# A change to a kernel

A Trainium2 kernel in raw Bass. Each change is traced through the code before it is run; then its result is given, and at the end why.

## The inputs

From the reference program:

~~~python
D_MODEL = 1024
BATCH = 1
SEQ = 256
DEPTH = 2
CHUNK = 64
Q_BLOCK = 128
N_MIXERS = 2
ATTN_HEADS = 8
ATTN_HEAD_DIM = D_MODEL // (2 * ATTN_HEADS)
ALIBI_MAX_BIAS = 8.0
MLSTM_INNER = 2 * D_MODEL
MLSTM_HEADS = 4
MLSTM_HEAD_DIM = MLSTM_INNER // MLSTM_HEADS
MLSTM_CONV = 4
QKV_BLOCK = 4
FFN_DENSE = ((8 * D_MODEL // 3 + 127) // 128) * 128
N_EXPERTS = 8
TOP_K = 2
FFN_EXPERT = 7 * D_MODEL // 2
N_ATTN_LAYERS = (DEPTH + 1) // 2
N_MLSTM_LAYERS = DEPTH // 2
NORM_EPS = 1e-6
kernel_name = 'hybrid_diffattn_mlstm_moe_trunk'
_drawn_inputs = setup_inputs
def setup_inputs(seed: int = 0) -> dict:
    key = jax.random.key(seed)
    ks = jax.random.split(key, 32)
    f32 = jnp.float32
    D, NA, NM = D_MODEL, N_ATTN_LAYERS, N_MLSTM_LAYERS
    DI, NH, DA = MLSTM_INNER, MLSTM_HEADS, ATTN_HEAD_DIM
    G = DI // QKV_BLOCK
    def nrm(k, shape, scale):
        return jax.random.normal(k, shape, f32) * scale
    b_gate = jnp.concatenate([nrm(ks[19], (NM, NH), 0.1),
                              jnp.linspace(3.0, 6.0, NH, dtype=f32)[None, :] + nrm(ks[20], (NM, NH), 0.1)], axis=-1)
    return {
        'x': nrm(ks[0], (BATCH, SEQ, D), 1.0),
        'c': nrm(ks[1], (BATCH, D), 1.0),
        'mod_w': nrm(ks[2], (DEPTH, D, 6 * D), D ** -0.5),
        'mod_b': nrm(ks[3], (DEPTH, 6 * D), 0.02),
        'norm_g': 1.0 + nrm(ks[4], (DEPTH, 4, D), 0.05),
        'attn_w_in': nrm(ks[5], (NA, D, 3 * D), D ** -0.5),
        'attn_w_out': nrm(ks[6], (NA, D, D), D ** -0.5),
        'attn_lambda': nrm(ks[7], (NA, 4, DA), 0.1),
        'attn_subln': 1.0 + nrm(ks[8], (NA, 2 * DA), 0.05),
        'ffn_w_gate': nrm(ks[9], (NA, D, FFN_DENSE), D ** -0.5),
        'ffn_w_up': nrm(ks[10], (NA, D, FFN_DENSE), D ** -0.5),
        'ffn_w_down': nrm(ks[11], (NA, FFN_DENSE, D), FFN_DENSE ** -0.5),
        'mlstm_w_in': nrm(ks[12], (NM, D, 2 * DI), D ** -0.5),
        'mlstm_conv_w': nrm(ks[13], (NM, MLSTM_CONV, DI), MLSTM_CONV ** -0.5),
        'mlstm_conv_b': nrm(ks[14], (NM, DI), 0.02),
        'mlstm_w_q': nrm(ks[15], (NM, G, QKV_BLOCK, QKV_BLOCK), QKV_BLOCK ** -0.5),
        'mlstm_w_k': nrm(ks[16], (NM, G, QKV_BLOCK, QKV_BLOCK), QKV_BLOCK ** -0.5),
        'mlstm_w_v': nrm(ks[17], (NM, G, QKV_BLOCK, QKV_BLOCK), QKV_BLOCK ** -0.5),
        'mlstm_w_gate': nrm(ks[18], (NM, 3 * DI, 2 * NH), (3 * DI) ** -0.5),
        'mlstm_b_gate': b_gate,
        'mlstm_skip': 1.0 + nrm(ks[21], (NM, DI), 0.05),
        'mlstm_norm': 1.0 + nrm(ks[22], (NM, DI), 0.05),
        'mlstm_w_out': nrm(ks[23], (NM, DI, D), DI ** -0.5),
        'moe_w_router': nrm(ks[24], (NM, D, N_EXPERTS), D ** -0.5),
        'moe_b_router': nrm(ks[25], (NM, N_EXPERTS), 0.01),
        'moe_w_gate': nrm(ks[26], (NM, N_EXPERTS, D, FFN_EXPERT), D ** -0.5),
        'moe_w_up': nrm(ks[27], (NM, N_EXPERTS, D, FFN_EXPERT), D ** -0.5),
        'moe_w_down': nrm(ks[28], (NM, N_EXPERTS, FFN_EXPERT, D), FFN_EXPERT ** -0.5),
    }
def setup_inputs(seed=0):
    import zlib
    import numpy as np
    out = dict(_drawn_inputs(seed))
    spreads = {}
    factors = {}
    for name, (base, spread) in spreads.items():
        noise = np.random.default_rng([zlib.crc32(name.encode()), seed]).standard_normal(out[name].shape)
        drawn = base * np.exp(spread * noise) if base else spread * noise
        out[name] = __import__('jax').numpy.asarray(drawn.astype(out[name].dtype))
    for name, factor in factors.items():
        out[name] = (out[name] * factor).astype(out[name].dtype)
    return out
~~~

## The kernel

This version passes the check below. Parts that the changes do not touch are left out, as marked.

~~~python
# ... lines 1 to 3 stand in the diff
ALU = mybir.AluOpType
ACT = mybir.ActivationFunctionType
F32 = mybir.dt.float32
I32 = mybir.dt.int32
U32 = mybir.dt.uint32
AX_X = mybir.AxisListType.X
P = 128
D = 1024
KT = D // P
S = 256
TT = S // P
# ... lines 15 to 22 left out
E = 8
FE = 7 * D // 2
# ... lines 25 to 32 left out
SLOTS = 7
SLOT = 4096
WC = 512
DK = SLOT // D
DOWN_CHUNKS = [2, 2, 2, 4, 4, 4, 4]
UB = 4
# ... lines 39 to 56 left out
PLAN = chunk_plan()
NPRE = len(PLAN)
EC = 3 * FE // WC
assert NPRE % SLOTS == 0 and EC % SLOTS == 0
PRE_USES = NPRE // SLOTS
# ... lines 62 to 69 left out
    return FILLS["cell"] + (6 * h - 2 if h else 0) + 3
EJ = FE // WC
FIRST = E - 1
RANKS = [0] + [(i + 1) // 2 if i % 2 else E - i // 2 for i in range(1, E)]
# ... lines 74 to 79 stand in the diff
    def next(self, k=1):
        self.n += k
        return self.n
def trunk(nc, a, out):
    with ExitStack() as ctx:
        def sb(name, shape, dt=F32):
            return ctx.enter_context(nc.sbuf_tensor(name, shape, dt))
        def sem(name):
            return ctx.enter_context(nc.semaphore(name))
# ... lines 89 to 93 left out
        scratch = flat_h[:, D:2 * D]
        ident = sb("ident", [P, P])
# ... lines 96 to 99 left out
        slot_iota = sb("slot_iota", [P, S])
# ... lines 101 to 104 left out
        modc = sb("modc", [P, 2, 48])
        mul_c = sb("mul_c", [P, 4, KT])
# ... lines 107 to 147 left out
        counts = sb("counts", [P, E], I32)
        order_e = sb("order_e", [P, E + 1], I32)
        rank_at = sb("rank_at", [P, E])
        per_e = sb("per_e", [P, E, 6])
        cur = sb("cur", [P, 6])
        arena = sb("arena", [P, 17712])
        at = [0]
        def area(n, first=None):
            if first is not None:
                at[0] = first
            at[0] += n
            assert at[0] <= 17712, at[0]
            return arena[:, at[0] - n:at[0]]
        xn = area(2048, 0).rearrange("p (t d) -> p t d", t=TT)
# ... lines 162 to 191 left out
        eh = area(ET * S).rearrange("p (k s) -> p k s", k=ET)
        ye = area(TT * D).rearrange("p (t d) -> p t d", t=TT)
        hx = ye
        y_sum = area(TT * D).rearrange("p (t d) -> p t d", t=TT)
        scat = area(TT * S).rearrange("p (t s) -> p t s", t=TT)
        sel = area(TT * S).rearrange("p (t s) -> p t s", t=TT)
        selw = area(TT * S).rearrange("p (t s) -> p t s", t=TT)
        pairs = area(2 * E * E).rearrange("p (b i e) -> p b i e", b=2, i=E)
        keys = area(E)
# ... lines 201 to 206 stand in the diff
        conv_b = lambda t: vecs[:, cA + 64 + t:cA + 65 + t]
        skip = lambda t: vecs[:, cA + 80 + t:cA + 81 + t]
        norm_m = lambda t: vecs[:, cA + 96 + t:cA + 97 + t]
# ... lines 210 to 219 left out
        landed = [sem(f"landed{s}") for s in range(SLOTS)]
        pe_read = sem("pe_read")
        freed = sem("freed")
# ... lines 223 to 271 left out
        sel_ready = sem("sel_ready")
        scat_full = sem("scat_full")
        scat_ready = sem("scat_ready")
        ye_ready = sem("ye_ready")
# ... lines 276 to 281 stand in the diff
            return xm[:, MK * h:MK * (h + 1), PAD:PAD + S]
        def head_weights(h):
            k = k_in[:, MK * h:MK * (h + 1), :].rearrange("p k s -> p (k s)")
            return k[:, 0:384], k[:, 384:768]
# ... lines 286 to 295 left out
        def slot_up(s, n=WC):
            return ring[:, s, 0:KT * n].rearrange("p (k n) -> p k n", n=n)
        def slot_down(s, k=DK):
            return ring[:, s, 0:k * D].rearrange("p (k n) -> p k n", n=D)
        order = {(m, f): i for i, (m, f, n, r) in enumerate(PLAN)}
# ... lines 301 to 319 left out
        def wait_chunk(eng, i):
            eng.wait_ge(landed[i % SLOTS], 16 * (i // SLOTS + 1))
        def expert_chunk(sp, e, c):
            s = c % SLOTS
            n_up = 2 * (FE // WC)
            if c < n_up:
                w = a["moe_w_gate"] if c % 2 == 0 else a["moe_w_up"]
                src = w[0][e].rearrange("(k p) n -> p k n", p=P)[:, :, (c // 2) * WC:(c // 2 + 1) * WC]
                sp.dma_start(slot_up(s), src).then_inc(landed[s], 16)
            else:
# ... lines 330 to 335 stand in the diff
            sp.dma_start(rows[0:8, 1, :], a["c"][0].rearrange("(t p) -> t p", p=P)).then_inc(rows_loaded, 16)
            sp.dma_start(rows[8:72, 1, :], a["norm_g"].rearrange("l i (t p) -> (l i t) p", p=P)).then_inc(rows_loaded, 16)
            sp.dma_start(rows[72:73, 1, :], a["attn_subln"]).then_inc(rows_loaded, 16)
            sp.dma_start(rows[0:96, 2, :], a["mod_b"].rearrange("l (t p) -> (l t) p", p=P)).then_inc(rows_loaded, 16)
            sp.dma_start(rows[0:64, 0, :], cw.rearrange("j (t p) -> (j t) p", p=P)).then_inc(rows_loaded, 16)
            sp.dma_start(rows[64:80, 0, :], a["mlstm_conv_b"][0].rearrange("(t p) -> t p", p=P)).then_inc(rows_loaded, 16)
            sp.dma_start(rows[80:96, 0, :], a["mlstm_skip"][0].rearrange("(t p) -> t p", p=P)).then_inc(rows_loaded, 16)
            sp.dma_start(rows[96:112, 0, :], a["mlstm_norm"][0].rearrange("(t p) -> t p", p=P)).then_inc(rows_loaded, 16)
            sp.dma_start(x[:], a["x"][0].rearrange("(t p) d -> p t d", p=P)).then_inc(x_loaded, 16)
            for i, (m, f, n, r) in enumerate(PLAN):
                if i >= SLOTS:
                    sp.wait_ge(*read_by[i - SLOTS])
                dst = slot_down(i % SLOTS, n) if m in ("attn_out", "down", "mlstm_out") else slot_up(i % SLOTS, n)
                sp.dma_start(dst, weights(m, f, n)).then_inc(landed[i % SLOTS], 16)
            for c in range(EC):
# ... lines 351 to 361 stand in the diff
            sp.wait_ge(stored, 16 * TT)
        def pool_program(pool):
            steps = Count()
            powers = Count()
# ... lines 366 to 401 left out
            def power(src, dst, width):
                pool.wait_ge(var_ready, powers.next())
                pool.tensor_tensor(dst, src, exponent[:, 0:width], ALU.pow).then_inc(rstd_ready, 1)
# ... lines 405 to 431 left out
        def act_program(act):
# ... lines 433 to 509 left out
            for ft in range(FT):
                act.wait_ge(u_full, u + ft + 1)
                act.activation(hid[:, ft, :], ps[:, (u + ft) % UB, 0:S], ACT.Silu).then_inc(silu_ready, 1)
# ... lines 513 to 521 left out
            for h in range(MH):
# ... lines 523 to 528 left out
                act.activation(z_in(h), z_in(h), ACT.Silu).then_inc(silu_ready, 1)
# ... lines 530 to 534 left out
            act.nop().then_inc(silu_moe, 2)
            act.nop().then_inc(turn_free, 2)
            def expert(e, width):
                tiles, sw = shape_of(width)
                act.wait_ge(scat_full, e + 1)
                act.activation(scat[:, 0:tiles, :],
                               ps[:, 4, 0:tiles * S].rearrange("p (t s) -> p t s", t=tiles), ACT.Copy).then_inc(scat_ready, 1)
                if tiles == 1:
                    for j in range(EJ + 1):
                        if j < EJ:
                            act.wait_ge(step_full, step_count(e, j))
                            if j >= 2:
                                act.wait_ge(turn_full, step_count(e, j - 2))
                            act.activation(hx[0:width, j % 2, 0:WC], ps[0:width, 2 * (j % 2)], ACT.Silu).then_inc(silu_moe, STEP)
                        if j:
                            m = j - 1
                            act.wait_ge(turn_full, step_count(e, m))
                            act.activation(eh[:, STEP * m:STEP * j, 0:width],
                                           ps[:, 6 + m % 2].rearrange("p (c s) -> p c s", c=STEP)[:, :, 0:width],
                                           ACT.Copy).then_inc(turn_free, STEP)
                else:
                    for ft in range(ET):
                        act.wait_ge(step_full, ft_count(e, ft))
                        act.activation(eh[:, ft, 0:width], ps[:, ft % UB, 0:width], ACT.Silu).then_inc(silu_moe, 1)
                    act.nop().then_inc(turn_free, ET)
                act.wait_ge(freed, e * EC + (SLOTS + EC))
                for st in range(tiles):
                    for n in range(tiles):
                        r = second_half(sw[st]) if n else slice(0, sw[st])
# ... lines 564 to 584 stand in the diff
                    return
                half = len(wider) // 2
                with eng.If(n > wider[half - 1]):
                    choose(wider[half:])
                    eng.nop()
                with eng.Else():
                    choose(wider[:half])
                    eng.nop()
            with eng.If(n > widths[0]):
                choose(widths[1:])
                eng.nop()
            with eng.Else():
                body(e, widths[0])
                eng.nop()
        def pe_program(pe):
            u = Count()
            reads = Count()
            def bank():
                n = u.next()
                if n > UB:
                    pe.wait_ge(u_free, n - UB)
# ... lines 606 to 643 left out
            def transposes(src, ready, before):
                fills = [bank() for _ in range(KT // 2)]
# ... lines 646 to 660 left out
            def project(matrix, chunks, lhs, free):
                pe.wait_ge(t_free, free)
                last = chunks[-1][0] + chunks[-1][1] - 1
# ... lines 664 to 724 left out
            def turn(h):
                pe.wait_ge(a_ready, h + 1)
                if h >= 2:
                    pe.wait_ge(aT_ready, h - 1)
                for i in range(3):
                    ins = pe.transpose(ps[:, 4 + h % 2, i * P:(i + 1) * P], probs[:, h % 2, 0, i * P:(i + 1) * P], ident[:])
                ins.then_inc(aT_full, 1)
# ... lines 732 to 757 left out
            for j in range(6):
                n = min(WC, FF - j * WC)
                ig, iu = chunk("gate", j * WC), chunk("up", j * WC)
                wg, wu = slot_up(ig % SLOTS, n), slot_up(iu % SLOTS, n)
# ... lines 762 to 884 left out
            def expert(e, width):
                tiles, sw = shape_of(width)
                wide = max(width, P)
                def arrived(c):
                    pe.wait_ge(landed[c % SLOTS], e * (16 * EC // SLOTS) + 16 * (PRE_USES + c // SLOTS + 1))
# ... lines 890 to 904 left out
                def step(j):
                    arrived(2 * j)
                    arrived(2 * j + 1)
                    if j >= 2:
                        pe.wait_ge(hx_ready, step_count(e, j - 2))
                    wg, wu = slot_up((2 * j) % SLOTS), slot_up((2 * j + 1) % SLOTS)
                    b = 2 * (j % 2)
                    low = second_half(width)
                    for k in range(KT):
                        if j == 0 and k >= KT // 2 and k % 2 == 0:
                            pe.wait_ge(xg_ready, e * (KT // 2) + (k // 2 + 1))
                        x_k = xg[:, k, 0:width]
                        pe.matmul(ps[0:width, b], x_k, wg[:, k, :], start=(k == 0), stop=(k == KT - 1))
                        ins = pe.matmul(ps[low, b + 1], x_k, wu[:, k, :], start=(k == 0), stop=(k == KT - 1))
                    ins.then_inc(step_full, STEP)
                def turn(j, chunks_read):
                    pe.wait_ge(hx_ready, step_count(e, j))
                    if j >= 2:
                        pe.wait_ge(turn_free, step_count(e, j - 2))
                    for c in range(STEP):
                        ins = pe.transpose(ps[:, 6 + j % 2, c * P:(c + 1) * P], hx[:, j % 2, c * P:(c + 1) * P], ident[:])
                        if c == 0 and chunks_read:
                            ins.then_inc(freed, chunks_read)
                    ins.then_inc(turn_full, STEP)
                def hidden_tile(ft):
# ... lines 930 to 935 left out
                    for half in range(2):
                        w = slot_up((2 * j + half) % SLOTS)
                        dst = ps[:, ft % UB, half * S:half * S + width]
                        for k in range(KT):
# ... lines 940 to 942 left out
                            if half == 0 and k == 0 and c == 0 and j:
                                ins.then_inc(freed, 2)
                    ins.then_inc(step_full, 1)
                def down(j):
                    c = 2 * EJ + j
                    arrived(c)
                    if tiles == 1:
                        pe.wait_ge(turn_free, step_count(e, j))
                    else:
                        pe.wait_ge(hx_ready, step_count(e, j))
                    w = slot_down(c % SLOTS)
                    for st in range(tiles):
                        for k in range(DK):
                            ft = DK * j + k
                            for n in range(2):
                                r = second_half(sw[st]) if n else slice(0, sw[st])
                                ins = pe.matmul(ps[r, 4 + 2 * st + n], eh[:, ft, st * P:st * P + sw[st]],
                                                w[:, k, n * 512:(n + 1) * 512], start=(ft == 0), stop=(ft == ET - 1))
                                if tiles == 2 and ft == st == n == 0:
                                    ins.then_inc(freed, 2)
                    ins.then_inc(freed, 1)
# ... lines 964 to 971 left out
                else:
                    for ft in range(ET):
                        hidden_tile(ft)
                    pe.nop().then_inc(turn_full, ET)
# ... lines 976 to 981 left out
                for t in range(TT):
                    for n in range(2):
                        for st in range(tiles):
                            ins = pe.matmul(ps[:, 4 + 2 * t + n], scat[0:sw[st], st, t * P:(t + 1) * P],
                                            ye[0:sw[st], st, n * 512:(n + 1) * 512], start=(st == 0), stop=(st == tiles - 1))
                ins.then_inc(spread, 1)
            pe.wait_ge(u_free, u.n)
# ... lines 989 to 996 stand in the diff
            powers = Count()
            xs = Count()
            sums = Count()
# ... lines 1000 to 1021 left out
            def modulation(n, first, last):
# ... lines 1023 to 1027 left out
                turned = ps[:, 6, 0:P].rearrange("p (i j) -> p j i", i=4)[:, first:last]
                dve.tensor_tensor(c(modc), turned, c(mod_b), ALU.add).then_inc(t_free, 1)
# ... lines 1030 to 1032 left out
            def variance(t):
                dve.wait_ge(sq_ready, sums.next())
                dve.tensor_scalar(var[:, t:t + 1], sq_sum[:, t:t + 1], 1.0 / D, EPS, ALU.mult, ALU.add).then_inc(var_ready, 1)
# ... lines 1036 to 1161 left out
            for j in range(6):
                n = min(WC, FF - j * WC)
                for c in range(n // P):
                    ft = 4 * j + c
# ... lines 1166 to 1311 left out
            index, chosen, weight, pick = rt[:, :, 5], rt[:, :, 6], rt[:, :, 7], rt[:, :, 8]
# ... lines 1313 to 1357 left out
            dve.tensor_copy(counts[:], placed[:, 0])
            dve.memset(order_e[:, E:E + 1], 0)
            dve.tensor_copy(order_e[:, 0:E], placed[:, 1]).then_inc(counts_ready, 1)
            gate_diagonals(3)
            gate_rows()
            dve.memset(y_sum, 0.0).then_inc(y_added, 1)
            dve.memset(ye, 0.0).then_inc(hx_ready, 2)
# ... lines 1365 to 1371 stand in the diff
                    dve.tensor_scalar(sel[:, t], slot_iota[:], cur[:, t:t + 1], cur[:, 2 + t:3 + t], ALU.is_equal, ALU.mult)
# ... lines 1373 to 1379 stand in the diff
                    for j in range(2):
                        k = 2 * i + j
                        ins = dve.tensor_scalar(xg[:, k, 0:width], ps[:, i, j * S:j * S + width], mul_c[:, 3, k:k + 1],
                                                modc[:, 1, 24 + k:25 + k], ALU.mult, ALU.add)
                    ins.then_inc(xg_ready, 1)
                if tiles == 1:
                    for j in range(EJ):
                        dve.wait_ge(silu_moe, step_count(e, j))
                        dve.tensor_tensor(hx[0:width, j % 2, 0:WC], hx[0:width, j % 2, 0:WC],
                                          ps[second_half(width), 2 * (j % 2) + 1], ALU.mult).then_inc(hx_ready, STEP)
                else:
                    for ft in range(ET):
                        dve.wait_ge(silu_moe, ft_count(e, ft))
# ... lines 1393 to 1399 stand in the diff
                else:
                    dve.nop().then_inc(half_ready, 1)
                dve.wait_ge(y_added, e + 1)
                dve.wait_ge(spread, e + 1)
                for t in range(TT):
                    for c in range(2):
                        r = slice(c * 512, (c + 1) * 512)
# ... lines 1407 to 1414 stand in the diff
                add_output(y_sum[:, t], t, powers.n - 1 + t, False)
        silu_moe = sem("silu_moe")
        gather_full = sem("gather_full")
# ... lines 1418 to 1458 left out
~~~

## The check

Each version is built for the chip and then run in the instruction-level simulator with its race detector on. The run must end, and the outputs must be finite and agree with the reference within bounds. A version can fail by a data race, a semaphore race, a deadlock, NaN or inf, wrong values, a read of memory that it has not written, or a refusal by the build. The simulator fills memory that was never written with NaN and refuses most reads of bytes that still belong to an earlier tile.

## Change 1, to the kernel above

~~~diff
--- before.py
+++ after.py
@@ -1,3 +1,4 @@
+from collections import namedtuple
 from contextlib import ExitStack
 import concourse.bass as bass
 from concourse import mybir
@@ -74,6 +75,38 @@
 STEP = WC // P
 WIDTHS = [P // 2] + list(range(P, S + 1, 16))
 COARSE = [P // 2, P, P + P // 2, S]
+LOOP_WIDTHS = [P // 2] + list(range(P, S + 1, 32))
+HALF = P // 2
+THIRD = RANKS.index(3)
+GROUPS = [[RANKS.index(r) for r in places] for places in ([1, 3, 5, 7], [2, 4, 6])]
+WIDE_WIDTHS = list(range(P, S + 1, 16))
+Unit = namedtuple("Unit", "member round wide fill fills turn down downs")
+def plan_groups():
+    fill = turn = down = 0
+    plans = []
+    for places in GROUPS:
+        units = []
+        for r in range(EJ):
+            for i in range(len(places)):
+                wide = i == 0
+                units.append(Unit(i, r, wide, fill, STEP if wide else 1, turn, down, STEP if wide else 1))
+                fill += units[-1].fills
+                down += units[-1].downs
+                turn += 0 if wide else 1
+        plans.append(units)
+    return plans
+UNITS = plan_groups()
+def group_order(g):
+    n = len(UNITS[g])
+    order = []
+    for s in range(n + 2):
+        if s < n:
+            order += [(s, 0), (s, 1)]
+        if s >= 2:
+            order.append((s - 2, 2))
+    return order
+GROUP_BASE = [EC, EC * (1 + len(GROUPS[0]))]
+GROUP_CHUNK = [{part: GROUP_BASE[g] + i for i, part in enumerate(group_order(g))} for g in range(2)]
 class Count:
     def __init__(self, start=0):
         self.n = start
@@ -201,6 +234,20 @@
         ranks = area(E)
         placed = area(2 * E).rearrange("p (b e) -> p b e", b=2)
         bn6 = sb("bn6", [P, TT, 6])
+        picked = sb("picked", [P, 2, 4, 6])
+        xq = area(KT * 448, 2048).rearrange("p (k s) -> p k s", k=KT)
+        ehw = area(STEP * S).rearrange("p (k s) -> p k s", k=STEP)
+        hn = area(2 * WC).rearrange("p (b n) -> p b n", b=2)
+        ehn = area(2 * STEP * HALF).rearrange("p (b k s) -> p b k s", b=2, k=STEP)
+        ytw = area(KT * S)
+        yn = area(3 * WC).rearrange("p (i n) -> p i n", i=3)
+        scat_w = area(TT * S).rearrange("p (t s) -> p t s", t=TT)
+        scat_n = area(3 * S).rearrange("p (i s) -> p i s", i=3)
+        assert at[0] <= 13312
+        yw = xq.rearrange("p k s -> p (k s)")[:, 0:TT * D].rearrange("p (t d) -> p t d", t=TT)
+        selw_w = ytw[:, 0:TT * S].rearrange("p (t s) -> p t s", t=TT)
+        selw_n = ytw[:, TT * S:TT * S + TT * 3 * P].rearrange("p (t i s) -> p t i s", t=TT, i=3)
+        sel_g = scratch[:, 0:TT * 448].rearrange("p (t s) -> p t s", t=TT)
         ps = ctx.enter_context(nc.psum_tensor("ps", [P, 8, 512], F32))
         cA, cB, cC = 0, P, 2 * P
         conv_w = lambda j, t: vecs[:, cA + j * IT + t:cA + j * IT + t + 1]
@@ -276,6 +323,26 @@
         spread = sem("spread")
         y_added = sem("y_added")
         stored = sem("stored")
+        group_picked = sem("group_picked")
+        group_sel = sem("group_sel")
+        group_gathered = sem("group_gathered")
+        group_x = sem("group_x")
+        group_selw = sem("group_selw")
+        group_turned = sem("group_turned")
+        group_scat = sem("group_scat")
+        filled = sem("filled")
+        silued = sem("silued")
+        mulled = sem("mulled")
+        turned = sem("turned")
+        copied = sem("copied")
+        down_full = sem("down_full")
+        added = sem("added")
+        y_turned = sem("y_turned")
+        yw_act = sem("yw_act")
+        yw_dve = sem("yw_dve")
+        group_spread = sem("group_spread")
+        group_added = sem("group_added")
+        moe_done = sem("moe_done")
         def y_banks(t):
             return ps[:, 4 + 2 * t:6 + 2 * t].rearrange("p b n -> p (b n)")
         def z_in(h):
@@ -330,6 +397,15 @@
                 j = c - n_up
                 src = a["moe_w_down"][0][e].rearrange("(k p) n -> p k n", p=P)[:, j * DK:(j + 1) * DK, :]
                 sp.dma_start(slot_down(s), src).then_inc(landed[s], 16)
+        def group_chunk(sp, e, r, part, c):
+            s = c % SLOTS
+            if part < 2:
+                w = a["moe_w_up"] if part else a["moe_w_gate"]
+                src = w[0][e].rearrange("(k p) n -> p k n", p=P)[:, :, r * WC:(r + 1) * WC]
+                sp.dma_start(slot_up(s), src).then_inc(landed[s], 16)
+            else:
+                src = a["moe_w_down"][0][e].rearrange("(k p) n -> p k n", p=P)[:, r * DK:(r + 1) * DK, :]
+                sp.dma_start(slot_down(s), src).then_inc(landed[s], 16)
         def sp_program(sp):
             sp.wait_ge(rows_clear, 1)
             cw = a["mlstm_conv_w"][0]
@@ -351,11 +427,22 @@
                 sp.wait_ge(freed, c + 1)
                 expert_chunk(sp, FIRST, c)
             sp.wait_ge(counts_ready, 1)
-            with sp.Fori(1, E) as i:
-                e = sp.value_load(order_e[0:1, bass.ds(i, 1)], min_val=0, max_val=E - 1)
-                for c in range(EC):
-                    sp.wait_ge(freed, i * EC + (c + 1))
-                    expert_chunk(sp, e, c)
+            third = sp.value_load(counts[0:1, THIRD:THIRD + 1], min_val=0, max_val=S)
+            with sp.If(third > HALF):
+                with sp.Fori(1, E) as i:
+                    e = sp.value_load(order_e[0:1, bass.ds(i, 1)], min_val=0, max_val=E - 1)
+                    for c in range(EC):
+                        sp.wait_ge(freed, i * EC + (c + 1))
+                        expert_chunk(sp, e, c)
+                sp.nop()
+            with sp.Else():
+                for g, places in enumerate(GROUPS):
+                    members = [sp.value_load(order_e[0:1, p:p + 1], min_val=0, max_val=E - 1) for p in places]
+                    for u, part in group_order(g):
+                        c = GROUP_CHUNK[g][(u, part)]
+                        sp.wait_ge(freed, c + 1)
+                        group_chunk(sp, members[UNITS[g][u].member], UNITS[g][u].round, part, c)
+                sp.nop()
             for t in range(TT):
                 sp.wait_ge(x_new, 3 * TT + t + 1)
                 sp.dma_start(out[0, t * P:(t + 1) * P, :], x[:, t]).then_inc(stored, 16)
@@ -564,21 +651,71 @@
                         src = ps[r, 4 + 2 * st + n]
                         ins = act.activation(ye[0:sw[st], st, n * 512:(n + 1) * 512], src, ACT.Copy)
                 ins.then_inc(ye_ready, 1)
-            with act.Fori(0, E) as e:
-                by_width(act, e, expert, COARSE)
-            act.wait_ge(y_added, 1 + E)
+            def group(g):
+                units = UNITS[g]
+                n = len(units)
+                def hidden(u):
+                    if u.wide:
+                        for ft in range(STEP):
+                            act.wait_ge(filled, u.fill + ft + 1)
+                            if ft == 0 and u.round:
+                                last = units[n // EJ * (u.round - 1)]
+                                act.wait_ge(down_full, last.down + last.downs)
+                            act.activation(ehw[:, ft], ps[:, (u.fill + ft) % UB, 0:S], ACT.Silu).then_inc(silued, 1)
+                    else:
+                        act.wait_ge(filled, u.fill + 1)
+                        if u.turn >= 2:
+                            act.wait_ge(turned, u.turn - 1)
+                        act.activation(hn[0:HALF, u.turn % 2], ps[0:HALF, u.fill % UB], ACT.Silu).then_inc(silued, 1)
+                def turned_hidden(u):
+                    act.wait_ge(turned, u.turn + 1)
+                    earlier = [v for v in units if not v.wide and v.turn == u.turn - 2]
+                    for v in earlier:
+                        act.wait_ge(down_full, v.down + v.downs)
+                    act.activation(ehn[:, u.turn % 2].rearrange("p k s -> p (k s)"), ps[:, 6 + u.turn % 2, 0:STEP * HALF],
+                                   ACT.Copy).then_inc(copied, 1)
+                for s in range(n + 1):
+                    if s < n:
+                        hidden(units[s])
+                    if s == 0:
+                        act.wait_ge(group_turned, g + 1)
+                        act.activation(scat_w, ps[:, 4].rearrange("p (t s) -> p t s", t=TT), ACT.Copy)
+                        narrow = len(GROUPS[g]) - 1
+                        act.activation(scat_n[:, 0:2], ps[:, 5].rearrange("p (i s) -> p i s", i=2), ACT.Copy)\
+                            .then_inc(group_scat, 1 if narrow > 2 else 2)
+                        if narrow > 2:
+                            act.activation(scat_n[:, 2], ps[:, 6, 0:S], ACT.Copy).then_inc(group_scat, 1)
+                    if s and not units[s - 1].wide:
+                        turned_hidden(units[s - 1])
+                for st in range(TT):
+                    act.wait_ge(y_turned, 4 * g + 2 * st + 1)
+                    act.activation(yw[:, st, 0:512], ps[:, 2 * st], ACT.Copy).then_inc(yw_act, 1)
+            by_width(act, 0, lambda e, width: expert(0, width), COARSE)
+            third = act.value_load(counts[0:1, THIRD:THIRD + 1], min_val=0, max_val=S)
+            with act.If(third > HALF):
+                with act.Fori(1, E) as e:
+                    by_width(act, e, expert, COARSE)
+                act.nop()
+            with act.Else():
+                for g in range(2):
+                    group(g)
+                act.nop()
+            act.wait_ge(moe_done, 1)
             for t in range(TT):
                 act.activation(xn[:, t], y_sum[:, t], ACT.Square, accum_out=sq_sum[:, t:t + 1]).then_inc(sq_ready, 1)
         def shape_of(width):
             return (width + P - 1) // P, [min(width - t, P) for t in range(0, width, P)]
         def second_half(sw):
             return slice(P // 2, P // 2 + sw) if sw <= P // 2 else slice(0, sw)
+        def down_banks(g, s):
+            return (0, 1, 2, 3) if UNITS[g][s + 1].turn % 2 else (0, 1, 3, 2)
         def ft_count(e, ft):
             return e * ET + (2 + ft + 1)
         def step_count(e, j):
             return ft_count(e, STEP * j + STEP - 1)
         def by_width(eng, e, body, widths):
-            n = eng.value_load(counts[0:1, bass.ds(e, 1)], min_val=0, max_val=S)
+            n = eng.value_load(counts[0:1, e:e + 1] if isinstance(e, int) else counts[0:1, bass.ds(e, 1)],
+                               min_val=0, max_val=S)
             def choose(wider):
                 if len(wider) == 1:
                     body(e, wider[0])
@@ -989,8 +1126,183 @@
             pe.nop().then_inc(step_full, 2)
             pe.nop().then_inc(turn_full, 2)
             pe.wait_ge(counts_ready, 1)
-            with pe.Fori(0, E) as e:
-                by_width(pe, e, expert, WIDTHS)
+            def group(g, w):
+                units = UNITS[g]
+                n = len(units)
+                narrow = len(GROUPS[g]) - 1
+                base = HALF * narrow
+                tiles, sw = shape_of(w)
+                owed = [0]
+                def arrived(s, part):
+                    c = GROUP_CHUNK[g][(s, part)]
+                    pe.wait_ge(landed[c % SLOTS], 16 * (PRE_USES + c // SLOTS + 1))
+                    return slot_up(c % SLOTS) if part < 2 else slot_down(c % SLOTS)
+                def free_owed(ins):
+                    if owed[0]:
+                        ins.then_inc(freed, owed[0])
+                        owed[0] = 0
+                def gather():
+                    pe.wait_ge(group_sel, g + 1)
+                    for k in range(KT):
+                        if k >= UB:
+                            pe.wait_ge(group_x, KT * g + k - UB + 1)
+                        for t in range(TT):
+                            ins = pe.matmul(ps[:, k % UB, 0:base + w], xn[:, t, k * P:(k + 1) * P], sel_g[:, t, 0:base + w],
+                                            start=(t == 0), stop=(t == TT - 1))
+                        ins.then_inc(group_gathered, 1)
+                def turn_selections():
+                    pe.wait_ge(group_selw, g + 1)
+                    if g:
+                        pe.wait_ge(group_added, g)
+                    else:
+                        pe.wait_ge(y_added, 2)
+                    for st in range(TT):
+                        for t in range(TT):
+                            ins = pe.transpose(ps[:, 4, st * S + t * P:st * S + (t + 1) * P],
+                                               selw_w[:, t, st * P:(st + 1) * P], ident[:])
+                            if st == t == 0:
+                                free_owed(ins)
+                    for i in range(narrow):
+                        for t in range(TT):
+                            ins = pe.transpose(ps[:, 5 + i // 2, (i % 2) * S + t * P:(i % 2) * S + (t + 1) * P],
+                                               selw_n[:, t, i], ident[:])
+                    ins.then_inc(group_turned, 1)
+                def step(s):
+                    u = units[s]
+                    wg, wu = arrived(s, 0), arrived(s, 1)
+                    if u.wide:
+                        for ft in range(STEP):
+                            if u.fill + ft >= UB:
+                                pe.wait_ge(mulled, u.fill + ft - UB + 1)
+                            for half, ws in enumerate((wg, wu)):
+                                dst = ps[:, (u.fill + ft) % UB, half * S:half * S + w]
+                                for k in range(KT):
+                                    if s == ft == half == 0:
+                                        pe.wait_ge(group_x, KT * g + max(k, u.fill % UB + UB) + 1)
+                                    ins = pe.matmul(dst, ws[:, k, ft * P:(ft + 1) * P], xq[:, k, base:base + w],
+                                                    start=(k == 0), stop=(k == KT - 1))
+                                    if ft == half == k == 0:
+                                        free_owed(ins)
+                            ins.then_inc(filled, 1)
+                    else:
+                        i = u.member - 1
+                        if u.fill >= UB:
+                            pe.wait_ge(mulled, u.fill - UB + 1)
+                        for k in range(KT):
+                            x_k = xq[:, k, HALF * i:HALF * (i + 1)]
+                            ins = pe.matmul(ps[0:HALF, u.fill % UB], x_k, wg[:, k, :], start=(k == 0), stop=(k == KT - 1))
+                            if k == 0:
+                                free_owed(ins)
+                            ins = pe.matmul(ps[HALF:P, u.fill % UB], x_k, wu[:, k, :], start=(k == 0), stop=(k == KT - 1))
+                        ins.then_inc(filled, 1)
+                    owed[0] += 2
+                def turn(s):
+                    u = units[s]
+                    pe.wait_ge(mulled, u.fill + 1)
+                    if u.turn >= 2:
+                        pe.wait_ge(copied, u.turn - 1)
+                    if s >= 2:
+                        pe.wait_ge(added, units[s - 2].down + units[s - 2].downs)
+                    pe.wait_ge(group_scat, 2 * (g + 1))
+                    for c in range(STEP):
+                        ins = pe.transpose(ps[:, 6 + u.turn % 2, c * HALF:(c + 1) * HALF],
+                                           hn[0:HALF, u.turn % 2, c * P:(c + 1) * P], ident[0:HALF, 0:HALF])
+                        if c == 0:
+                            free_owed(ins)
+                    ins.then_inc(turned, 1)
+                def down(s):
+                    u = units[s]
+                    wd = arrived(s, 2)
+                    if u.down:
+                        pe.wait_ge(added, u.down)
+                    if u.wide:
+                        pe.wait_ge(mulled, u.fill + u.fills)
+                        for b in down_banks(g, s):
+                            if b >= 2:
+                                pe.wait_ge(copied, units[s + 1].turn + (1 if b == down_banks(g, s)[-1] else 0))
+                            for half in range(2):
+                                dt = 2 * b + half
+                                for k in range(STEP):
+                                    ins = pe.matmul(ps[:, 4 + b, half * S:half * S + w], wd[:, k, dt * P:(dt + 1) * P],
+                                                    ehw[:, k, 0:w], start=(k == 0), stop=(k == STEP - 1))
+                                    if dt == k == 0:
+                                        free_owed(ins)
+                            ins.then_inc(down_full, 1)
+                    else:
+                        pe.wait_ge(copied, u.turn + 1)
+                        for k in range(STEP):
+                            for half in range(2):
+                                ins = pe.matmul(ps[half * HALF:(half + 1) * HALF, 4 + u.turn % 2], ehn[:, u.turn % 2, k],
+                                                wd[:, k, half * 512:(half + 1) * 512], start=(k == 0), stop=(k == STEP - 1))
+                                if k == half == 0:
+                                    free_owed(ins)
+                        ins.then_inc(down_full, 1)
+                    owed[0] += 1
+                def turn_wide_output():
+                    pe.wait_ge(mulled, units[-1].fill + units[-1].fills)
+                    last = units[n - 1 - narrow]
+                    pe.wait_ge(added, last.down + last.downs)
+                    for st in range(tiles):
+                        for dt in range(KT):
+                            b = 2 * st + dt // 4
+                            ins = pe.transpose(ps[0:sw[st], b, (dt % 4) * P:(dt % 4 + 1) * P],
+                                               ytw[:, dt * S + st * P:dt * S + st * P + sw[st]], ident[:])
+                            if st == dt == 0:
+                                free_owed(ins)
+                            if dt % 4 == 3:
+                                ins.then_inc(y_turned, 3 if tiles == 1 and dt == KT - 1 else 1)
+                def spread_outputs():
+                    pe.wait_ge(added, units[-1].down + units[-1].downs)
+                    for t in range(TT):
+                        for i in range(narrow):
+                            for half in range(2):
+                                r = slice(half * HALF, (half + 1) * HALF)
+                                pe.matmul(ps[:, 4 + 2 * t + half], scat_n[r, i, t * P:(t + 1) * P], yn[r, i],
+                                          start=(i == 0), stop=False)
+                    pe.wait_ge(yw_act, 2 * (g + 1))
+                    pe.wait_ge(yw_dve, 2 * (g + 1))
+                    for t in range(TT):
+                        for half in range(2):
+                            for st in range(tiles):
+                                ins = pe.matmul(ps[:, 4 + 2 * t + half], scat_w[0:sw[st], st, t * P:(t + 1) * P],
+                                                yw[0:sw[st], st, half * 512:(half + 1) * 512], start=False, stop=(st == tiles - 1))
+                    ins.then_inc(group_spread, 1)
+                gather()
+                for s in range(n + 2):
+                    if s < n:
+                        step(s)
+                    if s == 0:
+                        turn_selections()
+                    if 1 <= s <= n and not units[s - 1].wide:
+                        turn(s - 1)
+                    if s >= 2:
+                        down(s - 2)
+                turn_wide_output()
+                spread_outputs()
+            def by_wide_count(g):
+                n = pe.value_load(counts[0:1, GROUPS[g][0]:GROUPS[g][0] + 1], min_val=0, max_val=S)
+                def choose(wider):
+                    if len(wider) == 1:
+                        group(g, wider[0])
+                        return
+                    half = len(wider) // 2
+                    with pe.If(n > wider[half - 1]):
+                        choose(wider[half:])
+                        pe.nop()
+                    with pe.Else():
+                        choose(wider[:half])
+                        pe.nop()
+                choose(WIDE_WIDTHS)
+            by_width(pe, 0, lambda e, width: expert(0, width), WIDTHS)
+            third = pe.value_load(counts[0:1, THIRD:THIRD + 1], min_val=0, max_val=S)
+            with pe.If(third > HALF):
+                with pe.Fori(1, E) as e:
+                    by_width(pe, e, expert, LOOP_WIDTHS)
+                pe.nop()
+            with pe.Else():
+                for g in range(2):
+                    by_wide_count(g)
+                pe.nop()
         def dve_program(dve):
             steps = Count()
             u = Count()
@@ -1365,7 +1677,8 @@
             dve.wait_ge(counts_ready, 1)
             assert u.n == FILLS["moe"], u.n
             def select(e):
-                which = dve.value_load(order_e[0:1, bass.ds(e, 1)], min_val=0, max_val=E - 1)
+                which = dve.value_load(order_e[0:1, e:e + 1] if isinstance(e, int) else order_e[0:1, bass.ds(e, 1)],
+                                       min_val=0, max_val=E - 1)
                 dve.tensor_copy(cur[:], per_e[:, bass.ds(which, 1), :].rearrange("p a n -> p (a n)")).then_inc(cur_ready, 1)
                 dve.wait_ge(cur_ready, e + 1)
                 for t in range(TT):
@@ -1373,7 +1686,82 @@
                     ins = dve.tensor_scalar(selw[:, t], slot_iota[:], cur[:, t:t + 1], cur[:, 4 + t:5 + t],
                                             ALU.is_equal, ALU.mult)
                 ins.then_inc(sel_ready, 1)
-            def expert(e, width):
+            def select_group(g):
+                for i, p in enumerate(GROUPS[g]):
+                    which = dve.value_load(order_e[0:1, p:p + 1], min_val=0, max_val=E - 1)
+                    ins = dve.tensor_copy(picked[:, g, i], per_e[:, bass.ds(which, 1), :].rearrange("p a n -> p (a n)"))
+                ins.then_inc(group_picked, 1)
+                dve.wait_ge(group_picked, g + 1)
+                base = HALF * (len(GROUPS[g]) - 1)
+                for t in range(TT):
+                    for i in range(1, len(GROUPS[g])):
+                        dve.tensor_scalar(sel_g[:, t, HALF * (i - 1):HALF * i], slot_iota[:, 0:HALF], picked[:, g, i, t:t + 1],
+                                          picked[:, g, i, 2 + t:3 + t], ALU.is_equal, ALU.mult)
+                    ins = dve.tensor_scalar(sel_g[:, t, base:base + S], slot_iota[:], picked[:, g, 0, t:t + 1],
+                                            picked[:, g, 0, 2 + t:3 + t], ALU.is_equal, ALU.mult)
+                ins.then_inc(group_sel, 1)
+            def weigh_group(g):
+                for t in range(TT):
+                    for i in range(1, len(GROUPS[g])):
+                        dve.tensor_scalar(selw_n[:, t, i - 1].rearrange("p (c s) -> p c s", c=2),
+                                          slot_iota[:, 0:HALF].unsqueeze(1).broadcast_to([P, 2, HALF]), picked[:, g, i, t:t + 1],
+                                          picked[:, g, i, 4 + t:5 + t], ALU.is_equal, ALU.mult)
+                    ins = dve.tensor_scalar(selw_w[:, t], slot_iota[:], picked[:, g, 0, t:t + 1],
+                                            picked[:, g, 0, 4 + t:5 + t], ALU.is_equal, ALU.mult)
+                ins.then_inc(group_selw, 1)
+            def group(g):
+                units = UNITS[g]
+                n = len(units)
+                members = len(GROUPS[g])
+                cols = HALF * (members - 1) + S
+                for k in range(KT):
+                    dve.wait_ge(group_gathered, KT * g + k + 1)
+                    dve.tensor_scalar(xq[:, k, 0:cols], ps[:, k % UB, 0:cols], mul_c[:, 3, k:k + 1], modc[:, 1, 24 + k:25 + k],
+                                      ALU.mult, ALU.add).then_inc(group_x, 1)
+                weigh_group(g)
+                def products(u):
+                    if u.wide:
+                        for ft in range(STEP):
+                            dve.wait_ge(silued, u.fill + ft + 1)
+                            dve.tensor_tensor(ehw[:, ft], ehw[:, ft], ps[:, (u.fill + ft) % UB, S:2 * S], ALU.mult)\
+                                .then_inc(mulled, 1)
+                    else:
+                        dve.wait_ge(silued, u.fill + 1)
+                        h = hn[0:HALF, u.turn % 2]
+                        dve.tensor_tensor(h, h, ps[HALF:P, u.fill % UB], ALU.mult).then_inc(mulled, 1)
+                def sums(s):
+                    u = units[s]
+                    if u.round:
+                        last = units[s - members]
+                        dve.wait_ge(added, last.down + last.downs)
+                    elif u.wide:
+                        dve.wait_ge(group_turned, g + 1)
+                    for i, b in enumerate(down_banks(g, s) if u.wide else [u.turn % 2]):
+                        dve.wait_ge(down_full, u.down + i + 1)
+                        y = ytw[:, b * 512:(b + 1) * 512] if u.wide else yn[:, u.member - 1]
+                        if u.round:
+                            dve.tensor_tensor(y, y, ps[:, 4 + b], ALU.add).then_inc(added, 1)
+                        else:
+                            dve.tensor_copy(y, ps[:, 4 + b]).then_inc(added, 1)
+                for s in range(n + 2):
+                    if s < n:
+                        products(units[s])
+                    if s >= 2:
+                        sums(s - 2)
+                    if s == 4 and g == 0:
+                        select_group(1)
+                for st in range(TT):
+                    dve.wait_ge(y_turned, 4 * g + 2 * st + 2)
+                    dve.tensor_copy(yw[:, st, 512:1024], ps[:, 2 * st + 1]).then_inc(yw_dve, 1)
+                dve.wait_ge(group_spread, g + 1)
+                if g:
+                    dve.wait_ge(group_added, g)
+                for t in range(TT):
+                    for c in range(2):
+                        r = slice(c * 512, (c + 1) * 512)
+                        ins = dve.tensor_tensor(y_sum[:, t, r], y_sum[:, t, r], ps[:, 4 + 2 * t + c], ALU.add)
+                return ins
+            def expert(e, width, alone=False):
                 tiles, sw = shape_of(width)
                 for i in range(KT // 2):
                     dve.wait_ge(gather_full, e * (KT // 2) + (i + 1))
@@ -1393,7 +1781,10 @@
                         dve.tensor_tensor(eh[:, ft, 0:width], eh[:, ft, 0:width], ps[:, ft % UB, S:S + width],
                                           ALU.mult).then_inc(hx_ready, 1)
                 dve.wait_ge(scat_full, e + 1)
-                select(e + 1)
+                if alone:
+                    select_group(0)
+                else:
+                    select(e + 1)
                 if tiles == 1:
                     dve.wait_ge(freed, e * EC + (SLOTS + EC))
                     dve.tensor_copy(ye[0:width, 0, 512:1024], ps[second_half(width), 5]).then_inc(half_ready, 1)
@@ -1407,8 +1798,20 @@
                         ins = dve.tensor_tensor(y_sum[:, t, r], y_sum[:, t, r], ps[:, 4 + 2 * t + c], ALU.add)
                 ins.then_inc(y_added, 1)
             select(0)
-            with dve.Fori(0, E) as e:
-                by_width(dve, e, expert, COARSE)
+            by_width(dve, 0, lambda e, width: expert(0, width, True), COARSE)
+            third = dve.value_load(counts[0:1, THIRD:THIRD + 1], min_val=0, max_val=S)
+            with dve.If(third > HALF):
+                select(1)
+                with dve.Fori(1, E) as e:
+                    by_width(dve, e, expert, COARSE)
+                dve.wait_ge(y_added, E + 1)
+                dve.nop().then_inc(moe_done, 1)
+                dve.nop()
+            with dve.Else():
+                dve.wait_ge(y_added, 2)
+                group(0).then_inc(group_added, 1)
+                group(1).then_inc(moe_done, 1)
+                dve.nop()
             for t in range(TT):
                 variance(t)
             for t in range(TT):
~~~

### Trace

1. Hunks in order.
- Import and header: `LOOP_WIDTHS`, `THIRD`, `GROUPS`, the `UNITS` plan with running `fill`, `turn`, `down`, and `GROUP_CHUNK`.
- Allocation: `picked`; arena views from column 2048; `yw` over `xq`; `selw_w`/`selw_n` over `ytw`; `sel_g` in `scratch`.
- Twenty semaphores.
- SP: `group_chunk`, and a branch on `third` with slots c % 7, `freed` and `landed`.
- ACT: `group(g)`, reading banks 0-7. Expert 0 is peeled and the end waits `moe_done`.
- Helpers: `down_banks`, and `by_width` with an int e.
- PE: `group(g, w)`, banks 0-7.
- DVE: `select_group`, `weigh_group`, `group`, the `alone` flag and the branch.

2. Plan. `RANKS` is [0,1,7,2,6,3,5,4]. `GROUPS` is [[1,5,6,2],[3,7,4]] and `THIRD` is 5. The wide members hold ranks 1 and 2, the narrow ones ranks 3 to 7. If the places are sorted by count, `third <= 64` bounds every narrow member; the sort is in left-out lines. Group 0 has 28 units, fills 0-48, turns 0-20 and downs 0-48. Group 1 starts at fill 49, turn 21, down 49.

3. Arena. `xq` is 2048-5632, `ehw` ends at 6656, `hn` 7680, `ehn` 8192, `ytw` 10240, `yn` 11776, `scat_w` 12288 and `scat_n` 13056. With `eh` 7168 wide and `ye` 2048 wide, the asserted 13312 fits the start of `y_sum`. `sel_g` needs 896 of the 1024 columns of `scratch`. `selw_n` ends at 512+768=1280 of 2048.

4. Does the peeled expert keep its counts? `y_added` is 1 from the memset and 2 after expert 0. In the loop branch `select(1)` takes `cur_ready` to 2 and `sel_ready` to 2, where the old `select(e+1)` would have left them. DVE has waited `scat_full` 1, so PE has read `sel` and `selw`. Seven more experts give 9 = E+1, then `moe_done`. `LOOP_WIDTHS` against `COARSE`: PE 160 gives sw [128,32], the others [128,64]. `second_half(32)` is rows 64-96, inside rows 64-128, so the halves line up.

5. Ring. `freed` is 28 after expert 0. Group 0 chunk 21 waits `freed` 22, which means chunk 14 was read. `landed` is 16*(PRE_USES+3+1), the same formula as expert 0. The SP order is (s,0),(s,1),(s-2,2), and PE runs `step(s)`, `turn(s-1)`, `down(s-2)`. `owed` 2 after a step goes out on the next selection transpose, turn or down, and `owed` 1 on the next step, while a step is left. The Trainium skill says matmuls complete in program order, so such an increment covers the earlier reads. In a wide `down` the first bank in either order is 0, so `dt == k == 0` is the first matmul. `turn_wide_output` frees the last. 84 chunks give 112, and group 1 starts at chunk 105 waiting 106. This agrees.

6. Could PE overwrite a gather bank before DVE reads it? In group 0, k=4 waits `group_x` 1. `step(0)` writes bank 0 and waits max(0,4)+1=5, so k=4 was read. Bank 1 follows the k=7 wait, which is 8. In group 1 fill 49 is bank 1, last gathered at k=5. The wait is 8+5+1=14, exactly k=5. The group 1 gather itself writes banks 0-3 without waits for k<4, but `spread_outputs` waited `yw_act` 2 and `yw_dve` 2, the last reads of those banks. Closed.

7. Hidden banks. `mulled` u.fill+ft-3 covers the fill four back. ACT reads the bank before DVE does, ordered by `silued`. A narrow step puts gate in rows 0-63 and up in rows 64-127 of one bank, both with `start` at k=0. Would one clear the other's bits? The Trainium skill's PSUM page gives the zero region as bank × written quadrants, and quadrants 0-1 and 2-3 are disjoint. Closed.

8. Banks 6 and 7 are shared by turns and wide downs. Group 0, unit 4 is wide and unit 5 has turn 3, so `down_banks` is (0,1,2,3). Bank 6 waits `copied` 3, meaning turn 2 was copied. Bank 7 waits `copied` 4, meaning turn 3 was. Unit 0: unit 1 has turn 0 in bank 6, the order is (0,1,3,2), and bank 6 goes last with `copied` 1. `turn(6)` waits `added` for unit 4, so DVE has read the wide result. `turn(1)` waits `group_scat` 2, so the selection in bank 6 was copied. Banks 4 and 5 are held by `added >= u.down`. No collision.

9. Can the stages block each other? At PE iteration s, `turn(s-1)` needs `mulled` of s-1 and `added` of s-3, both in DVE iteration s-1. Wide `down(s-2)` needs `turned_hidden(s-1)`, which ACT does after `hidden(s)`, which needs `filled` from `step(s)`, issued earlier. A narrow down needs the copy in ACT iteration s-1. DVE `sums(s-2)` follows `products(s)`, which needs only step s and ACT. ACT at a new wide unit waits for the down of the previous wide unit, which is at least three units old and was issued by iteration s-1. No cycle. `select_group(1)` at s=4 waits only its own `group_picked`.

10. SBUF reuse. `hn` waits `turned` turn-1. `ehn` waits the down of turn-2. `ehw` waits the last wide down. DVE writes `ytw` for the first wide unit only after `group_turned`, so the selections are read. `yw` over `xq` is written after `y_turned`, which follows all PE steps. Group 1's `xq` writes wait `group_gathered` 9, which follows PE's `yw` reads. `sel_g` is rewritten after all eight gathers. `scat_n` in group 1 is written after `group_turned` 2, behind the spread. At entry, `turn_selections` waits `y_added` 2 before banks 4-7. Ordered.

11. Unwritten or wrong columns. DVE reads 448 columns where PE may write 192+128. The rest is older bank contents; only the first w are used later. With `tiles == 1`, `y_turned` jumps by 3, so both copies of st=1 run on old values and are not used by the spread. Narrow selection columns are doubled by `broadcast_to`, so `scat_n[64:128]` matches `yn[64:128]`, which holds output columns 512-1023. Row operands start at 0 or 64 on both sides. Each bank gets `start` at i=0, then accumulates narrow and wide. The two halves go to different banks, so row tiles 0 and 64 do not share one.

12. Legality. The new DVE instructions have one PSUM input. Transposes write `[128,64]` fp32 from 64-row operands with `ident[0:64,0:64]`. The moving width is at most 448. `y_sum` updates of group 1 wait `group_added`, and ACT waits `moe_done` from the last add.

13. Weighing. No fault follows from the printed lines. The riskiest access is the wide down into banks 6 and 7 while ACT copies turned activations, closed by `pe.wait_ge(copied, units[s + 1].turn + ...)` with `added` in `turn`. The residual risk is left-out users of `scratch`, the total SBUF space and the rank ordering. The forecast is a pass.

Verdict before the run: it passes the check (chance of passing: 80 in 100).

### Result

The version failed with a data race.

~~~text
PsumBankConflict: PSUM bank conflict (core 0): PE WRITE(ps) and the earlier PE WRITE(ps) both use PSUM bank 5, partitions 0-31, and nothing orders them: the earlier instruction is PE instruction #4246 and engine PE is only synchronized with PE instructions through #4242. PSUM collision: two Tensor Engine matmuls from different row tiles (stationary operands at SBUF partitions 64 and 0, tiling mode 64x128) write the same PSUM bank quadrant (partitions 0-127 and 0-127) without ordering. The PE array runs different row tiles of one tiling mode concurrently; on trn2 this is NRT error 1004 (PSUM_COLLISION) at 4 or more fp32 columns per matmul and silently wrong sums at 1-2 columns.
Prior Instruction I-36561 :  PE Matmult out=[dt.float32@ps_set+2560:[[4096, 128], [1, 512]]] in=[dt.float32@arena_set+1144320:[[17712, 64], [1, 512]], dt.float32@arena_set+1146112:[[17712, 64], [1, 128]]] start_tensor_calc=False stop_tensor_calc=False tile_size=(64, 128) tile_position=(64, 0) 
Current Instruction I-36571 :  PE Matmult out=[dt.float32@ps_set+2560:[[4096, 128], [1, 512]]] in=[dt.float32@arena_set+3584:[[17712, 48], [1, 512]], dt.float32@arena_set+12032:[[17712, 48], [1, 128]]] start_tensor_calc=False stop_tensor_calc=True tile_size=(64, 128) tile_position=(0, 0) 
~~~

## Trying a fix

The message names two PE writes of PSUM bank 5, from row tiles 64 and 0, both in tiling mode 64x128. The earlier is the last narrow matmul of `spread_outputs` at t=0, half=1: its operands start at row 64. The current one is the wide matmul at t=0, half=1, st=1: width 176 gives `sw` [128, 48], and `scat_w[0:sw[st], ...]` with 48 rows takes a 64-row tile at row 0. The waits on `yw_act` and `yw_dve` do not cover the narrow matmuls. Step 11 compared only narrow halves. Bank 7 at t=1 has the same slip. Widths 176 and 192 both give it. A repair must keep the second wide tile out of a row tile; all 128 rows do that for both banks and both groups, without another semaphore.

~~~diff
--- before.py
+++ after.py
@@ -1265,6 +1265,6 @@
                         for half in range(2):
                             for st in range(tiles):
-                                ins = pe.matmul(ps[:, 4 + 2 * t + half], scat_w[0:sw[st], st, t * P:(t + 1) * P],
-                                                yw[0:sw[st], st, half * 512:(half + 1) * 512], start=False, stop=(st == tiles - 1))
+                                ins = pe.matmul(ps[:, 4 + 2 * t + half], scat_w[:, st, t * P:(t + 1) * P],
+                                                yw[:, st, half * 512:(half + 1) * 512], start=False, stop=(st == tiles - 1))
                     ins.then_inc(group_spread, 1)
                 gather()
~~~

Every wide spread matmul becomes a 128-row one, like the st=0 matmul that followed the narrow ones in bank 5 without a report. The added `yw` rows hold older contents of banks 2 and 3, written by hidden fills and likely finite; the matching `scat_w` rows are selections past the expert's count, likely zero, as padding up to `w` already required. No count changes. The remaining risk is group 1, which the stop hid, and values. Chance of passing: 82 in 100.

The patched version passed the check.

The run bears out the cause and the guesses that the extra rows are finite and weighted zero; not run on a chip. No order is added, and nothing of the change is given up. Two statements are false. "must keep the second wide tile out": a wait on the narrow matmuls would also serve. "group 1, which the stop hid": arena column 12544 (`scat_n`, i=1), the last narrow in t=0, half=1, is in group 1.

## Why change 1 failed

The rule is in the message and in the Trainium skill's PSUM page: different row tiles of one tiling mode may not write one bank and quadrant at once. Before the change, the spread read `scat` and `ye` from row 0 only. With 128 rows the wide pass has no 64-row tile. Chip harm is not settled: a full-array st=0 matmul stood between the pair, and whether it separates them is unknown.

The trace in hindsight. Step 11 failed. It wrote "The two halves go to different banks, so row tiles 0 and 64 do not share one". That holds inside the narrow pass only. The same step noted that each bank then accumulates narrow and wide, yet it did not compute the row tile of `scat_w[0:sw[st], st, ...]` for each entry of `WIDE_WIDTHS`. That list and the row-tile rule are both printed, so the pair could be listed before the run.

Step 7 checked two matmuls that share a bank only for `has_written` bits and written quadrants. Two slips did not decide the run. Step 5 said that the `owed` 2 after a step goes out on a selection transpose, turn or down, but at s=1 neither `turn` nor `down` runs, so `step(2)` releases it. Step 12 put the moving width at no more than 448, but `wg[:, k, :]`, the narrow `wd` slices and the spread operands are 512 wide, which is still within the limit. Step 13 then wrote "No fault follows from the printed lines", which is false, ranked the wide down against ACT copies as riskiest and passed over TensorE against TensorE. The patched version leaves those other accesses as they were, and it passed.

To carry over. When several matmuls write one PSUM bank, list the start partition and row count of each stationary operand for every width variant. Writes from two different row tiles of one tiling mode into the same quadrant of that bank need an ordering, even if they belong to separate loops.
